# A change to a kernel

A Trainium2 kernel in raw Bass. Each change is traced through the code before it is run; then its result is given, and at the end why.

## The inputs

From the reference program:

~~~python
D_MODEL = 1024
BATCH = 1
SEQ = 1024
DEPTH = 1
HEAD_DIM = 64
RET_HEADS = 8
NSA_Q_HEADS = 8
NSA_KV_HEADS = 2
NSA_GROUP = NSA_Q_HEADS // NSA_KV_HEADS
RET_WIDTH = RET_HEADS * HEAD_DIM
NSA_WIDTH = NSA_Q_HEADS * HEAD_DIM
MIX_WIDTH = RET_WIDTH + NSA_WIDTH
KV_WIDTH = NSA_KV_HEADS * HEAD_DIM
RET_CHUNK = 128
RET_THETA = 10000.0
ROPE_THETA = 500000.0
ROPE_DIM = HEAD_DIM // 4
CMP_BLOCK = 32
CMP_STRIDE = 16
CMP_HIDDEN = 256
SEL_BLOCK = 64
SEL_TOPK = 16
WINDOW = 512
NSA_QBLOCK = 64
N_BRANCH = 3
D_FF = 2816
CONV_WIDTH = 3
PLE_DIM = 256
EPS = 1e-6
IN_SIZES = [RET_WIDTH, RET_WIDTH, RET_WIDTH, RET_WIDTH,
            NSA_WIDTH,
            KV_WIDTH, KV_WIDTH, KV_WIDTH, KV_WIDTH, KV_WIDTH, KV_WIDTH,
            NSA_Q_HEADS * N_BRANCH]
IN_WIDTH = int(sum(IN_SIZES))
IN_SPLITS = [int(v) for v in np.cumsum(IN_SIZES)[:-1]]
kernel_name = 'hymba_retnet_nsa_convffn_ple'
_drawn_inputs = setup_inputs
def setup_inputs(seed: int = 0) -> dict:
    key = jax.random.key(seed)
    ks = jax.random.split(key, 24)
    nrm = lambda k, shape, s: jax.random.normal(k, shape, jnp.float32) * s
    L = DEPTH
    inp = {}
    inp['x'] = nrm(ks[0], (BATCH, SEQ, D_MODEL), 1.0)
    inp['p'] = nrm(ks[1], (DEPTH, BATCH, SEQ, PLE_DIM), 1.0)
    offset = jax.random.randint(ks[2], (BATCH, 1), 0, 4096, dtype=jnp.int32)
    inp['positions'] = offset + jnp.arange(SEQ, dtype=jnp.int32)[None, :]
    inp['norm_mix_w'] = 1.0 + nrm(ks[3], (L, D_MODEL), 0.02)
    inp['w_in'] = nrm(ks[4], (L, D_MODEL, IN_WIDTH), D_MODEL ** -0.5)
    inp['ret_gn_w'] = 1.0 + nrm(ks[5], (L, RET_WIDTH), 0.02)
    inp['cmp_pos'] = nrm(ks[6], (L, CMP_BLOCK, HEAD_DIM), 0.02)
    inp['cmp_k_w1'] = nrm(ks[7], (L, CMP_BLOCK * HEAD_DIM, CMP_HIDDEN), (CMP_BLOCK * HEAD_DIM) ** -0.5)
    inp['cmp_k_w2'] = nrm(ks[8], (L, CMP_HIDDEN, HEAD_DIM), CMP_HIDDEN ** -0.5)
    inp['cmp_v_w1'] = nrm(ks[9], (L, CMP_BLOCK * HEAD_DIM, CMP_HIDDEN), (CMP_BLOCK * HEAD_DIM) ** -0.5)
    inp['cmp_v_w2'] = nrm(ks[10], (L, CMP_HIDDEN, HEAD_DIM), CMP_HIDDEN ** -0.5)
    inp['w_out'] = nrm(ks[11], (L, MIX_WIDTH, D_MODEL), MIX_WIDTH ** -0.5)
    inp['norm_ffn_w'] = 1.0 + nrm(ks[12], (L, D_MODEL), 0.02)
    inp['ffn_w_up'] = nrm(ks[13], (L, D_MODEL, 2 * D_FF), D_MODEL ** -0.5)
    inp['ffn_conv_w'] = nrm(ks[14], (L, CONV_WIDTH, D_FF), CONV_WIDTH ** -0.5)
    inp['ffn_conv_b'] = nrm(ks[15], (L, D_FF), 0.01)
    inp['ffn_w_down'] = nrm(ks[16], (L, D_FF, D_MODEL), D_FF ** -0.5)
    inp['ple_w'] = nrm(ks[17], (L, PLE_DIM, D_MODEL), PLE_DIM ** -0.5)
    inp['ple_gate_w'] = nrm(ks[18], (L, D_MODEL, D_MODEL), D_MODEL ** -0.5)
    inp['final_norm_w'] = 1.0 + nrm(ks[19], (D_MODEL,), 0.02)
    return inp
def setup_inputs(seed=0):
    import zlib
    import numpy as np
    out = dict(_drawn_inputs(seed))
    spreads = {}
    factors = {'norm_mix_w': 3.512,
     'ret_gn_w': 6.956,
     'cmp_pos': 57.99,
     'norm_ffn_w': 11.945,
     'ffn_conv_b': 32.301,
     'final_norm_w': 22.845,
     'p': 8.0,
     'ple_w': 8.0,
     'ple_gate_w': 8.0}
    for name, (base, spread) in spreads.items():
        noise = np.random.default_rng([zlib.crc32(name.encode()), seed]).standard_normal(out[name].shape)
        drawn = base * np.exp(spread * noise) if base else spread * noise
        out[name] = __import__('jax').numpy.asarray(drawn.astype(out[name].dtype))
    for name, factor in factors.items():
        out[name] = (out[name] * factor).astype(out[name].dtype)
    return out
~~~

## The kernel

This version passes the check below. Parts that the changes do not touch are left out, as marked.

~~~python
from contextlib import ExitStack
import numpy as np
import concourse.bass as bass
from concourse import mybir
ALU = mybir.AluOpType
ACT = mybir.ActivationFunctionType
AX_X = mybir.AxisListType.X
F32 = mybir.dt.float32
F32R = mybir.dt.float32r
BF16 = mybir.dt.bfloat16
I32 = mybir.dt.int32
P = 128
S = 1024
D = 1024
NT = S // P
NK = D // P
HD = 64
RH = 8
QH = 8
G = 2
RG = QH // G
CMP_BLOCK, CMP_STRIDE, CMP_HID = 32, 16, 256
NCMP = (S - CMP_BLOCK) // CMP_STRIDE + 1
CJ = CMP_BLOCK // 2
# ... lines 25 to 33 left out
CH = 512
CW = [CH] * 6 + [2 * P + 3 * QH]
NCH = len(CW)
ROPE_R, ROPE_N = HD // 2, HD // 8
NA = ROPE_R + ROPE_N
PI_IN = 3.1415925
MAGIC = 1.5 * 2.0 ** 23
DBG = {}
C_ID = 0
# ... lines 43 to 49 left out
C_INV = C_CD + RH
C_HALF = C_INV + NA
C_N = C_HALF + NT
# ... lines 53 to 69 left out
    for at, half, theta in ((0, ROPE_R, 10000.0), (ROPE_R, ROPE_N, 500000.0)):
# ... lines 71 to 81 left out
class Region:
    def __init__(self, nc, at):
        self.nc, self.at = nc, at
    def put(self, name, shape, dt):
        size = {BF16: 2}.get(dt, 4) * int(np.prod(shape[1:]))
        t = self.nc.alloc_sbuf_tensor_at(name, shape, dt, offset=self.at)
        self.at += (size + 127) // 128 * 128
        return t
def build(nc, xt, x, pt, pos, cst_d, wmix_d, wffn_d, gnw, w_in, cpos, ck_w1, ck_w2, cv_w1, cv_w2,
          w_out, w_up, conv_d, w_down, ple_w, ple_gw, fnw, out):
    proj_d = nc.dram_tensor("proj_d", [S, 6 * CH + 2 * P], F32, **DBG).ap()
    reto_d = nc.dram_tensor("reto_d", [S, RH * HD], F32, **DBG).ap()
    ctx = ExitStack()
    with ctx:
        def sem(name):
            return ctx.enter_context(nc.semaphore(name))
        def sems(name, n):
            return [sem(f"{name}{i}") for i in range(n)]
        ps = ctx.enter_context(nc.psum_tensor("ps", [P, 8, 512], F32))
        base = Region(nc, 16512 + 64)
        cst = base.put("cst", [P, C_N], F32)
        ident_r = base.put("ident_r", [P, P], F32R)
# ... lines 104 to 107 left out
        ident_f = cst[:, C_ID:C_ID + P]
        diag_b, far_b = masks_b[:, 0:P], masks_b[:, P:2 * P]
        cmp_b = masks_b[:, 2 * P:].rearrange("p (t n) -> p t n", t=NT)
        START = base.at
        r1 = Region(nc, START)
        xth = r1.put("xth", [P, NK, S], F32R)
        xtl = r1.put("xtl", [P, NK, S], F32R)
# ... lines 115 to 126 stand in the diff
        ret_at = r1.at
        r = Region(nc, ret_at)
        rin = r.put("rin", [P, 4, CH], F32)
        q2_at = r.at
# ... lines 131 to 135 left out
        vh_at = r.at
# ... lines 137 to 143 left out
        stl = r.put("stl", [P, 4, P], F32R)
        stf = r.put("stf", [P, RH, HD], F32)
# ... lines 146 to 151 stand in the diff
        gst = r.put("gst", [P, 4, RH], F32)
        r = Region(nc, ret_at)
        xraw = r.put("xraw", [P, NK, S], F32)
        xsq = r.put("xsq", [P, 2, CH], F32)
        xacc = r.put("xacc", [P, S], F32)
        assert r.at <= r1.at + 44 * 1024
        r = Region(nc, ret_at)
# ... lines 159 to 166 left out
        a = Region(nc, START)
        nsah = a.put("nsah", [P, 4, S], F32R)
        nsal = a.put("nsal", [P, 4, S], F32R)
        reth = a.put("reth", [P, 4, S], F32R)
        retl = a.put("retl", [P, 4, S], F32R)
        OUT_AT = a.at
# ... lines 173 to 182 stand in the diff
        NPT = 2
        pth = a.put("pth", [P, NPT, 512], F32R)
# ... lines 185 to 211 stand in the diff
        NOW = NK
        OW_PLACE = (3, 4, 5, 0, 1, 2, 6, 7)
        owh, owl, owraw = [], [], []
        for i in range(NOW):
            o = Region(nc, LATE_AT + OW_PLACE[i] * 8 * CH * 2)
            owh.append(o.put(f"owh{i}", [P, 2, CH], F32R))
            owraw.append(nc.alloc_sbuf_tensor_at(f"owraw{i}", [P, 2, CH], F32, offset=o.at))
# ... lines 219 to 223 left out
        htl = f.put("htl", [P, NK, S], F32R)
        assert f.at == OUT_AT
        f = Region(nc, LATE_AT)
# ... lines 227 to 229 left out
        WD_AT = f.at
# ... lines 231 to 239 stand in the diff
        ffh = f.put("ffh", [P, 2, S], F32R)
        ffl = f.put("ffl", [P, 2, S], F32R)
        assert f.at >= OW_END
# ... lines 243 to 284 left out
        xt_in, w_in_s = sems("xt_in", NK), sems("w_in", RR)
        cst_r = sem("cst_r")
        xh_done, sq_done, xl_done = sem("xh_done"), sem("sq_done"), sem("xl_done")
        acc_done, ss_done, ms_done, rstd_done = sem("acc_done"), sem("ss_done"), sem("ms_done"), sem("rstd_done")
        red_done, sin_done = sem("red_done"), sem("sin_done")
        wh_done, wl_done, w_used = sem("wh_done"), sem("wl_done"), sem("w_used")
        pj_done, act_ev, dve_rd, dve_st = sem("pj_done"), sem("act_ev"), sem("dve_rd"), sem("dve_st")
# ... lines 292 to 298 left out
        tq_done, tk_done, qt_done, ks_done, kx_done = sem("tq_done"), sem("tk_done"), sem("qt_done"), sem("ks_done"), sem("kx_done")
        sc_done, sd_done, sth_done, stl_done = sem("sc_done"), sem("sd_done"), sem("sth_done"), sem("stl_done")
        cr_done, kv_done, in_done = sem("cr_done"), sem("kv_done"), sem("in_done")
        st_done, sh_done, sl_done = sem("st_done"), sem("sh_done"), sem("sl_done")
        oread, osub_done, osq_done, var_done, orstd_done, oout_done = (
            sem("oread"), sem("osub_done"), sem("osq_done"), sem("var_done"), sem("orstd_done"), sem("oout_done"))
        reto_s = sem("reto_s")
        NS = NCH * NT
# ... lines 307 to 309 left out
        def act_steps(s):
            return sum(u // NT in ACT_CH for u in range(s))
        def copy_steps(s):
            return sum(u // NT in (4, 5) for u in range(s))
        def stored(eng, s):
            eng.wait_ge(store_s[s % NST], 16 * (s // NST + 1))
# ... lines 316 to 331 left out
        def ret_slots(s, k, table):
            m = s * NK + k - RET0
            for r in (m // RSLOTS - 1, m // RSLOTS):
# ... lines 335 to 346 stand in the diff
        qk_done, nb_done, exp_done, norm_done, pv_done = (
            sem("qk_done"), sem("nb_done"), sem("exp_done"), sem("norm_done"), sem("pv_done"))
        swap_done, csum_done, nsah_done, nsal_done = sem("swap_done"), sem("csum_done"), sem("nsah_done"), sem("nsal_done")
        h_in, wfb_in = sem("h_in"), sem("wfb_in")
# ... lines 351 to 353 left out
        wu_in, wd_in, taps_in = sems("wu_in", 2), sem("wd_in"), sems("taps_in", 2)
        wuh_done, wul_done, wdh_done, wdl_done = sem("wuh_done"), sem("wul_done"), sem("wdh_done"), sem("wdl_done")
        up_g, up_v, gate_ev, tap_done, conv_done, silu_done = (
            sem("up_g"), sem("up_v"), sem("gate_ev"), sem("tap_done"), sem("conv_done"), sem("silu_done"))
# ... lines 358 to 364 stand in the diff
        frs_done, fin_done = sem("frs_done"), sem("fin_done")
        out_s = sems("out_s", 2)
        NV = NT * G
# ... lines 368 to 440 left out
        def bc(ap, shape):
            return ap.to_broadcast(shape)
        block = ctx.enter_context(nc.Block())
        @block.sync
        def _(sp):
# ... lines 446 to 452 left out
            def load_x(half, k):
                if half:
                    sp.wait_ge(xt_in[k], 16)
                tok = slice(half * CH, (half + 1) * CH)
                sp.dma_start(xraw[:, k, tok], xt[k * P:(k + 1) * P, tok]).then_inc(xt_in[k], 16)
# ... lines 458 to 467 left out
            for k in range(3, NK):
# ... lines 469 to 471 left out
                if k == 4:
                    sp.dma_start(cst[:], cst_d).then_inc(cst_in, 16)
            for k in range(NK):
                load_x(1, k)
# ... lines 476 to 498 stand in the diff
                t, g_ = divmod(v, G)
                at = 4 * CH + g_ * RG * HD
                sp.dma_start(aqr[:, v % 2], proj_d[t * P:(t + 1) * P, at:at + RG * HD]).then_inc(aqr_in[v % 2], 16)
            def load_ret(t):
# ... lines 503 to 509 stand in the diff
            def load_ow(i):
                half, k = divmod(2 * i, NK)
                sp.dma_start(owraw[i][:], w_out[k * P:(k + 2) * P, half * CH:(half + 1) * CH].rearrange("(a p) n -> p a n", p=P)) \
                    .then_inc(xt_in[i], 16)
            sp.wait_ge(tr_full, turns_of["turn_p", NV - 2, len(key_tiles(NV - 2)) - 1] + 1)
            for i in range(3):
                load_ow(i)
            sp.wait_ge(qk_done, 2 * RG * NV)
            sp.dma_start(h[:], x.rearrange("(t p) d -> p t d", p=P)).then_inc(h_in, 16)
# ... lines 519 to 524 stand in the diff
                    if first:
                        sp.wait_ge(exp_done, 2 * RG * NV)
# ... lines 527 to 537 left out
                sp.dma_start(taps[:, u], conv_d[bass.ds(f, 1)].rearrange("o p n -> p (o n)")).then_inc(taps_in[u], 16)
# ... lines 539 to 543 left out
            sp.dma_start(pwraw[:], ple_w.rearrange("(k p) n -> p k n", p=P)).then_inc(pw_in, 16)
# ... lines 545 to 617 left out
        def _(act):
# ... lines 619 to 644 left out
            def evac(s):
# ... lines 646 to 652 left out
                src, dst, by = ps[:, proj_bank(s), :], stage[:, s % NST, :], rstd[:, t:t + 1]
# ... lines 654 to 689 left out
            def qt_copy(r, f):
# ... lines 691 to 696 left out
                nc.scalar.activation(qt[:].rearrange("p a d -> p (a d)"), ps[:, 2, :], ACT.Copy).then_inc(qt_done, 1)
            def kx_copy(r, f):
                n = 2 * r + f
                act.wait_ge(ks_done, n + 1)
# ... lines 701 to 703 left out
                nc.scalar.activation(kx[0:HD], ks[HD:P].bitcast(F32), ACT.Copy).then_inc(kx_done, 1)
            def st_high(r, f):
                n = 2 * r + f
                act.wait_ge(sd_done, n + 1)
                if n:
                    act.wait_ge(in_done, n)
                nc.scalar.activation(sth[:], sd[:], ACT.Copy).then_inc(sth_done, 1)
            def state_high(r):
                if r == NT - 1:
                    return
                act.wait_ge(st_done, r + 1)
                if r:
                    act.wait_ge(cr_done, 2 * r)
                nc.scalar.activation(sh[:], stf[:], ACT.Copy).then_inc(sh_done, 1)
# ... lines 718 to 723 stand in the diff
                     41: [(o_square, ())]}
            for s in range(NS + 1):
                for k in range(NK):
                    if k == 0 and s >= 1:
                        evac(s - 1)
# ... lines 729 to 760 stand in the diff
                if v:
                    act.wait_ge(tr_full, turns_of["turn_q", v - 1] + 1)
                nc.scalar.activation(aq2[:, :, 0], aqr[:, v % 2].rearrange("p (r d) -> p r d", r=RG), ACT.Copy,
                                     scale=SCALE).then_inc(aqh_done, 1)
            def q_turned(st):
                v = st[1]
                act.wait_ge(tr_full, turns_of[st] + 1)
                if v >= 2:
                    act.wait_ge(qk_done, 2 * RG * (v - 1))
                nc.scalar.activation(aqt[:, v % 2], ps[:, turn_bank(st), :], ACT.Copy).then_inc(tr_h, 1)
            def exponentials(v, i):
                n, t = 2 * RG * v + i, v // G
                r_, br = divmod(i, 2)
# ... lines 774 to 788 left out
            def p_high(st):
# ... lines 790 to 795 left out
                nc.scalar.activation(to, ps[0:w, turn_bank(st), :], ACT.Copy).then_inc(tr_h, 1)
            def ret_high(st):
                t = st[1]
                act.wait_ge(tr_full, turns_of[st] + 1)
                nc.scalar.activation(reth[:, :, t * P:(t + 1) * P], ps[:, turn_bank(st), :].rearrange("p (k n) -> p k n", k=4),
                                     ACT.Copy).then_inc(tr_h, 1)
            def ow_high(i):
                ow_in(act, i)
                nc.scalar.activation(owh[i][:], owraw[i][:], ACT.Copy).then_inc(owh_done, 1)
            def swap(st):
# ... lines 806 to 810 left out
                c_ = comb[:, 0].rearrange("p (a n) -> p a n", a=2)
                nc.scalar.activation(c_[0:HD], o_[HD:P, :, 0], ACT.Copy)
                nc.scalar.activation(c_[HD:P], o_[0:HD, :, 1], ACT.Copy).then_inc(swap_done, 1)
            def nsa_high(st):
                v = st[1]
                t, g_ = divmod(v, G)
# ... lines 817 to 824 stand in the diff
                     "sum": swap, "combine": nsa_high}.get(st[0], skip)(st)
                if n < 2 * RG * NV:
                    exponentials(*divmod(n, 2 * RG))
# ... lines 828 to 834 left out
            def ht_high(t):
                for q in range(2):
                    e = 2 * t + q
                    act.wait_ge(ht_full, e + 1)
                    nc.scalar.activation(hth[:, 4 * q:4 * q + 4, t * P:(t + 1) * P],
                                         ps[:, ht_bank(e), :].rearrange("p (k n) -> p k n", k=4), ACT.Copy).then_inc(ht_h, 1)
            def wu_high(f, u, first):
                for i in range(2):
# ... lines 843 to 845 left out
                    nc.scalar.activation(wuh[u][:, i * 4:i * 4 + 4], wuraw[:, i], ACT.Copy).then_inc(wuh_done, 1)
# ... lines 847 to 868 left out
            def ffn_act(f, u, q, first, last=False):
# ... lines 870 to 883 left out
                nc.scalar.activation(act_[:], gate[:, 2:S + 2], ACT.Identity, scale=taps[:, u, 2:3],
                                     bias=taps[:, u, 3:4]).then_inc(tap_done, 1)
# ... lines 886 to 935 left out
        def _(pe):
# ... lines 937 to 941 left out
            def transpose_r(out, in_):
                return nc.tensor.transpose(out.bitcast(F32R), in_, ident_r[:])
# ... lines 944 to 1016 left out
            def state_sum(r, hd):
                if r == NT - 1:
                    return
                if hd == 0:
                    pe.wait_ge(kdl_done, r + 1)
                    pe.wait_ge(vl_done, r + 1)
                    if r:
                        pe.wait_ge(st_done, r)
# ... lines 1025 to 1029 left out
            def intra(r, f, i):
                if i == 0:
                    pe.wait_ge(stl_done, 2 * r + f + 1)
                    pe.wait_ge(vl_done, r + 1)
                    if f == 0 and r:
                        pe.wait_ge(oread, r)
                hd = 4 * f + i
# ... lines 1037 to 1042 stand in the diff
                    table[13 * f + at].append((fn, (f,)))
                for at, fn in ((9, scores), (11, cross)):
# ... lines 1045 to 1048 left out
            for hd, at in enumerate((6, 7, 8, 13, 14, 19, 20, 21)):
# ... lines 1050 to 1063 left out
            pe.wait_ge(cst_r, 1)
            for s in range(NT, NS):
# ... lines 1066 to 1112 stand in the diff
                    if turn_list[n][0] == "turn_q" or whole(turn_list[n]):
                        pe.wait_ge(tr_h, n + 1)
# ... lines 1115 to 1149 left out
            def p_turn(st):
                v, j = st[1:]
                br, _, at, w = key_tiles(v)[j]
                pe.wait_ge(norm_done, 2 * RG * (v + 1) - (br == 0))
# ... lines 1154 to 1157 left out
            def pv(st):
                v, j = st[1:]
                tiles = key_tiles(v)
                br, kt, _, w = tiles[j]
                turn, g_ = ("turn_p", v, j), v % G
                at = place_of[turn]
                if whole(turn):
                    pe.wait_ge(tr_h, turns_of[turn] + 1)
                else:
# ... lines 1167 to 1172 stand in the diff
                if whole(turn):
                    mm = nc.tensor.matmul(out_, vals.bitcast(F32), ptw[0:w, at], start=first, stop=last)
# ... lines 1175 to 1178 left out
            def ret_turn(st):
                t = st[1]
                pe.wait_ge(aro_in[t % 2], 16 * (t // 2 + 1))
                turn_free(st)
# ... lines 1183 to 1189 stand in the diff
                    {"turn_q": q_turn, "turn_p": p_turn, "output": pv, "turn_ret": ret_turn}.get(st[0], skip)(st)
                if n + 1 < 2 * RG * NV:
                    qk(*divmod(n + 1, 2 * RG))
            def out_product(n, k):
                t, half = UNITS[n]
                tok = slice(t * P, (t + 1) * P)
# ... lines 1196 to 1351 left out
        def _(dve):
# ... lines 1353 to 1434 left out
            def evac(s):
# ... lines 1436 to 1443 left out
                src, dst = ps[:, proj_bank(s), :], stage[:, s % NST, :]
# ... lines 1445 to 1526 left out
            def o_var(r):
                dve.wait_ge(osq_done, r + 1)
                chain(nc.vector.reduce_sum(gst[:, 0], osq[:], AX_X))
                nc.vector.tensor_scalar(gst[:, 2], gst[:, 0], 1.0 / HD, EPS, ALU.mult, ALU.add).then_inc(var_done, 1)
            def o_out(r):
                dve.wait_ge(orstd_done, r + 1)
                dve.wait_ge(rin_s[3], 16 * (r + 1))
                if r:
                    dve.wait_ge(reto_s, 16 * r)
# ... lines 1536 to 1544 left out
            for s in range(NS + 1):
                for k in range(NK):
                    if k == 0 and s >= 1:
                        evac(s - 1)
# ... lines 1549 to 1588 stand in the diff
                nc.vector.scalar_tensor_tensor(aq2[:, :, 1], aqr[:, v % 2].rearrange("p (r d) -> p r d", r=RG), SCALE,
                                               aq2[:, :, 0].bitcast(F32), ALU.mult, ALU.subtract).then_inc(aql_done, 1)
            def row_max(v, i):
                n, t, br = 2 * RG * v + i, v // G, i % 2
                dve.wait_ge(qk_done, n + 1)
                m = n % 4
                s_ = ps[:, 2 * br:2 * br + 2, :].rearrange("p a n -> p (a n)")
# ... lines 1596 to 1631 left out
            def ret_low(st):
# ... lines 1633 to 1635 left out
                low(retl[:, :, tok], ps[:, turn_bank(st), :].rearrange("p (k n) -> p k n", k=4), reth[:, :, tok]).then_inc(tr_l, 1)
            def add_parts(st):
                v = st[1]
                dve.wait_ge(swap_done, v + 1)
                if v:
                    dve.wait_ge(nsal_done, v)
                o_ = ps[:, 7, :].rearrange("p (a b n) -> p a b n", a=2, b=2)
                c_ = comb[:].rearrange("p c (a n) -> p c a n", a=2)
                nc.vector.tensor_tensor(c_[0:HD, 1], o_[0:HD, :, 0], c_[0:HD, 0], ALU.add)
                nc.vector.tensor_tensor(c_[HD:P, 1], o_[HD:P, :, 1], c_[HD:P, 0], ALU.add).then_inc(csum_done, 1)
            def nsa_low(st):
                v = st[1]
                t, g_ = divmod(v, G)
                c_ = comb[:].rearrange("p c (a n) -> p c a n", a=2)
                dve.wait_ge(nsah_done, v + 1)
                tok = slice(t * P, (t + 1) * P)
                low(nsal[:, 2 * g_:2 * g_ + 2, tok], c_[:, 1], nsah[:, 2 * g_:2 * g_ + 2, tok]).then_inc(nsal_done, 1)
# ... lines 1653 to 1659 stand in the diff
                due = 0 <= behind < RG * NV
                if n < 2 * RG * NV:
                    row_max(*divmod(n, 2 * RG))
                if n % 2 == 0 and due:
                    guarded = guard_sum(*divmod(behind, RG))
                    inverted = invert_sum(*divmod(behind, RG), guarded)
# ... lines 1666 to 1675 left out
            def stream_ms(t):
                dve.wait_ge(hsq_done, t + 1)
                nc.vector.tensor_scalar(hst[:, 1, t:t + 1], hst[:, 0, t:t + 1], 1.0 / D, EPS, ALU.mult, ALU.add).then_inc(hms_done, 1)
# ... lines 1679 to 1796 left out
def laid_out(i):
# ... lines 1798 to 1810 left out
    return dict(
# ... lines 1812 to 1814 left out
        cv_w1=c(f["cmp_v_w1"][0]), cv_w2=c(f["cmp_v_w2"][0]), w_out=c(f["w_out"][0]), w_up=c(up), conv_d=c(conv),
# ... lines 1816 to 1828 left out
~~~

## The check

Each version is built for the chip and then run in the instruction-level simulator with its race detector on. The run must end, and the outputs must be finite and agree with the reference within bounds. A version can fail by a data race, a semaphore race, a deadlock, NaN or inf, wrong values, a read of memory that it has not written, or a refusal by the build. The simulator fills memory that was never written with NaN and refuses most reads of bytes that still belong to an earlier tile.

## Change 1, to the kernel above

~~~diff
--- before.py
+++ after.py
@@ -115,12 +115,16 @@
         RW, RR = 13, 3
         wh = r1.put("wh", [P, RW, CH], F32R)
         wl = r1.put("wl", [P, RW, CH], F32R)
+        wraw_at = r1.at
         wraw = r1.put("wraw", [P, RR, CH], F32)
         NST = 3
+        stage_at = r1.at
         stage = r1.put("stage", [P, NST, CH], F32)
+        rop_at = r1.at
         ropa = r1.put("ropa", [P, CH], F32)
         ropb = r1.put("ropb", [P, CH], F32)
         tab = r1.put("tab", [P, 4, NT, NA], F32)
+        rstd_at = r1.at
         rstd = r1.put("rstd", [P, NT], F32)
         ms = r1.put("ms", [P, NT], F32)
         gnb = r1.put("gnb", [P, RH * HD], F32)
@@ -146,6 +150,7 @@
         stt = r.put("stt", [P, RH, HD], F32)
         sh = r.put("sh", [P, RH, HD], F32R)
         sl = r.put("sl", [P, RH, HD], F32R)
+        oc_at = r.at
         oc = r.put("oc", [P, RH, HD], F32)
         osq = r.put("osq", [P, RH, HD], F32)
         oout = r.put("oout", [P, RH, HD], F32)
@@ -173,10 +178,8 @@
         aks = a.put("aks", [P, 2, G, S], F32R)
         akx = a.put("akx", [P, 2, G, S], F32R)
         av2 = a.put("av2", [P, 2, NT, G, 2 * HD], F32R)
-        cks = a.put("cks", [P, G * NCMP + 2], F32R)
-        ckx = a.put("ckx", [P, G * NCMP + 2], F32R)
-        cv2 = a.put("cv2", [NCMP, G, 2 * HD], F32R)
         aro = a.put("aro", [P, 2, RH * HD], F32)
+        aqr = a.put("aqr", [P, 2, RG * HD], F32)
         PROB_AT = a.at
         NPR = S + (WIN_T + 1) * P + HD
         prob = a.put("prob", [P, 2, RG, NPR], F32)
@@ -185,27 +188,43 @@
         ptl = a.put("ptl", [P, NPT, 512], F32R)
         NPW = 2
         ptw = a.put("ptw", [P, NPW, 512], F32)
-        aqr = a.put("aqr", [P, 2, RG * HD], F32)
+        comb = a.put("comb", [P, 2, 2 * P], F32)
+        AQ_AT = a.at
         aq2 = a.put("aq2", [P, RG, 2, HD], F32R)
         aqt = a.put("aqt", [P, 2, 512], F32R)
-        comb = a.put("comb", [P, 2, 2 * P], F32)
+        cks = a.put("cks", [P, G * NCMP + 2], F32R)
+        ckx = a.put("ckx", [P, G * NCMP + 2], F32R)
+        cv2 = a.put("cv2", [NCMP, G, 2 * HD], F32R)
         mx = a.put("mx", [P, 4, 2], F32)
         nb = a.put("nb", [P, 4, 2], F32)
         den = a.put("den", [P, 4, 3], F32)
         rd = a.put("rd", [P, 4, 3], F32)
         assert a.at <= 229344, a.at
-        kraw = nc.alloc_sbuf_tensor_at("kraw", [P, NT, 4, P], F32, offset=q2_at)
+        NPAIR = S // P // 2
         vraw = nc.alloc_sbuf_tensor_at("vraw", [P, NT, 2, P], F32, offset=ret_at)
-        assert q2_at + NT * 4 * P * 4 <= vh_at and ret_at + NT * 2 * P * 4 <= q2_at
-        b = Region(nc, q2_at + NT * 4 * P * 4)
-        kspl = b.put("kspl", [P, 2, NT, G, 2, HD], F32R)
-        b = Region(nc, START)
-        cw1 = b.put("cw1", [P, 2, CJ, CMP_HID], F32)
-        cb = b.put("cb", [P, 2, CJ, G * NCMP], F32)
+        assert ret_at + NT * 2 * P * 4 <= q2_at
+        b = Region(nc, q2_at)
+        ksraw = b.put("ksraw", [P, NT, 2, P], F32)
+        cvraw = nc.alloc_sbuf_tensor_at("cvraw", [P, 2, NPAIR, G, 2, HD], F32, offset=b.at)
+        kspl = b.put("kspl", [P, 2, NT, G, 3, HD], F32R)
+        assert b.at <= AQ_AT and b.at <= oc_at
+        xw = nc.alloc_sbuf_tensor_at("xw", [P, 2 * NK, S], F32, offset=START)
+        KTW = 2 * HD + 2
+        b = Region(nc, rop_at)
+        kT = b.put("kT", [P, 2, 8, KTW], F32)
+        assert b.at <= rstd_at
+        b = Region(nc, wraw_at + 2 * RG * HD * 4)
         chidT = b.put("chidT", [P, 2, 2, G * NCMP], F32)
         cw2 = b.put("cw2", [P, 2, 2, HD], F32)
         cposb = b.put("cposb", [P, CJ], F32)
-        c2 = b.put("c2", [G * NCMP, 2 * HD], F32R)
+        hb = b.put("hb", [P, 2, 2], F32)
+        warm = b.put("warm", [P, 2], F32)
+        assert b.at <= stage_at
+        c2 = nc.alloc_sbuf_tensor_at("c2", [G * NCMP, 3 * HD], F32R, offset=rop_at + 8448)
+        assert rop_at + 8448 + 3 * HD * 4 <= rstd_at
+        def cw1(i, j, half):
+            at = j % 2 * CMP_HID + half * P
+            return xw[:, i * NK + j // 2, at:at + P]
         o = Region(nc, OUT_AT)
         h = o.put("h", [P, NT, D], F32)
         LATE_AT = o.at
@@ -231,9 +250,9 @@
         wdraw = f.put("wdraw", [P, D], F32)
         wdh = f.put("wdh", [P, 2, D], F32R)
         wdl = f.put("wdl", [P, 2, D], F32R)
-        taps = f.put("taps", [P, 2, 4], F32)
         GATE_AT = f.at
         gate = f.put("gate", [P, S + 2], F32)
+        taps = f.put("taps", [P, 2, 4], F32)
         act_ = f.put("act_", [P, S], F32)
         FFA_AT = f.at
         ffa = f.put("ffa", [P, S], F32)
@@ -335,12 +354,18 @@
                 if 0 <= r < NT:
                     for fn, args in table.get(m - RSLOTS * r, ()):
                         fn(r, *args)
-        kraw_in, vraw_in, cpos_in, comp_in = sem("kraw_in"), sem("vraw_in"), sem("cpos_in"), sems("comp_in", 2)
-        kt_done, cb_done, hid_done, gelu_done = sem("kt_done"), sem("cb_done"), sem("hid_done"), sem("gelu_done")
+        cvraw_in, ksraw_in, vraw_in, cpos_in, comp_in = sem("cvraw_in"), sem("ksraw_in"), sem("vraw_in"), sem("cpos_in"), sems("comp_in", 2)
+        kt_done, hid_done, gelu_done = sem("kt_done"), sem("hid_done"), sem("gelu_done")
+        kT_done, KT0, pos_done, POS0, hb_done, HB0 = xh_done, 2 * NK, ss_done, 2, sin_done, 2
         ck_done, ckh_done, ckl_done, ckt_done, cks_done, ckx_done = (
             sem("ck_done"), sem("ckh_done"), sem("ckl_done"), sem("ckt_done"), sem("cks_done"), sem("ckx_done"))
-        kh_done, kl_done, kk_done, aks_done, akx_done, akx2_done = (
-            sem("kh_done"), sem("kl_done"), sem("kk_done"), sem("aks_done"), sem("akx_done"), sem("akx2_done"))
+        cv_done, CV0, cvh_done, CVH0, cvl_done, CVL0 = acc_done, 2 * NK, xl_done, 2 * NK, rstd_done, 2
+        kh_done, khx_done, kl_done, kk_done, aks_done, akx_done = (
+            sem("kh_done"), sem("khx_done"), sem("kl_done"), sem("kk_done"), sem("aks_done"), sem("akx_done"))
+        KT_STEP = NS - 2
+        KSTEPS = [(br, g_, q4) for br in range(2) for g_ in range(G) for q4 in range(2)]
+        def kk_bank(e):
+            return 2 if e % 2 == 0 else 5
         aqr_in, aro_in = sems("aqr_in", 2), sems("aro_in", 2)
         aqh_done, aql_done = sem("aqh_done"), sem("aql_done")
         tr_full, tr_h, tr_l = sem("tr_full"), sem("tr_h"), sem("tr_l")
@@ -358,7 +383,7 @@
         ffa_done, ffh_done, ffl_done, dn_done, dn_add = sem("ffa_done"), sem("ffh_done"), sem("ffl_done"), sem("dn_done"), sem("dn_add")
         conv_mid = sem("conv_mid")
         gwh_done, gwl_done = sem("gwh_done"), sem("gwl_done")
-        pw_in, pe_in, PART0, gw_in, GW0 = comp_in[0], comp_in[1], 32, xt_in, 48
+        pw_in, pe_in, PART0, gw_in, GW0 = comp_in[0], comp_in[1], 48, xt_in, 48
         gt_full, gt_h, gt_l = sem("gt_full"), sem("gt_h"), sem("gt_l")
         pg_done, sig_done, pmul_done, pg_add = sem("pg_done"), sem("sig_done"), sem("pmul_done"), sem("pg_add")
         fsq_done, FSQ0, fms_done, FMS0 = sq_done, 2 * NK, ms_done, 2
@@ -476,23 +501,31 @@
             sp.dma_start(gnb[:], gnw.partition_broadcast(P)).then_inc(cst_in, 16)
             for j in range(NK, NCH * NK):
                 load_slice(j)
-            sp.wait_ge(tk_done, 2 * NT)
-            sp.wait_ge(tq_done, 2 * NT)
+            sp.wait_ge(wl_done, NCH * NK)
+            sp.dma_start(cposb[:], cpos).then_inc(cpos_in, 16)
+            for i in range(2):
+                sp.dma_start(cw2[:, i], (ck_w2, cv_w2)[i].rearrange("(j p) n -> p j n", p=P)).then_inc(comp_in[i], 16)
             sp.wait_ge(kd_done, NT)
             sp.wait_ge(kv_done, NT - 1)
             for s in range(6 * NT - NST, 6 * NT):
                 stored(sp, s)
-            part = lambda c, n: proj_d[:, c * CH:c * CH + n * P].rearrange("(t p) (a c) -> p t a c", p=P, a=n)
-            sp.dma_start(kraw[:], part(5, 4)).then_inc(kraw_in, 16)
-            sp.wait_ge(pj_done, NS)
-            sp.dma_start(cposb[:], cpos).then_inc(cpos_in, 16)
-            for i in range(2):
-                sp.dma_start(cw1[:, i], (ck_w1, cv_w1)[i].rearrange("(j p) n -> p j n", p=P)).then_inc(comp_in[i], 16)
-                sp.dma_start(cw2[:, i], (ck_w2, cv_w2)[i].rearrange("(j p) n -> p j n", p=P)).then_inc(comp_in[i], 16)
-            for s in range(NS - NST, NS):
-                stored(sp, s)
-            sp.wait_ge(reto_s, 16 * NT)
-            sp.dma_start(vraw[:], part(6, 2)).then_inc(vraw_in, 16)
+            for i, col in enumerate((0, 3)):
+                at = 5 * CH + col * P
+                for g_ in range(G):
+                    for b_ in range(2):
+                        src = proj_d[:, at + g_ * HD:at + (g_ + 1) * HD].rearrange("(t p b) d -> b p t d", p=P, b=2)[b_]
+                        sp.dma_start(cvraw[:, i, :, g_, b_], src).then_inc(cvraw_in, 16)
+            def load_cw1(i):
+                for b_ in range(2):
+                    sp.dma_start(xw[:, i * NK:(i + 1) * NK, b_ * CMP_HID:(b_ + 1) * CMP_HID],
+                                 (ck_w1, cv_w1)[i].rearrange("(r b p) n -> b p r n", p=P, b=2)[b_]).then_inc(comp_in[i], 16)
+            part = lambda c, at, n: proj_d[:, c * CH + at * P:c * CH + (at + n) * P].rearrange("(t p) (a c) -> p t a c", p=P, a=n)
+            sp.wait_ge(pj_done, 6 * NT + NT // 2)
+            load_cw1(0)
+            sp.wait_ge(tk_done, 2 * NT)
+            sp.wait_ge(tq_done, 2 * NT)
+            sp.dma_start(ksraw[:], part(5, 1, 2)).then_inc(ksraw_in, 16)
+            load_cw1(1)
             def load_q(v):
                 if v >= 2:
                     sp.wait_ge(aql_done, v - 1)
@@ -503,7 +536,14 @@
                 if t >= 2:
                     sp.wait_ge(tr_full, turns_of["turn_ret", t - 2] + 1)
                 sp.dma_start(aro[:, t % 2], reto_d[t * P:(t + 1) * P, :]).then_inc(aro_in[t % 2], 16)
-            for v in range(NV):
+            load_q(0)
+            load_q(1)
+            for s in range(NS - NST, NS):
+                stored(sp, s)
+            sp.wait_ge(reto_s, 16 * NT)
+            sp.dma_start(vraw[:], part(6, 0, 2)).then_inc(vraw_in, 16)
+            load_ret(0)
+            for v in range(2, NV):
                 load_q(v)
                 if v % 2 == 0:
                     load_ret(v // 2)
@@ -519,6 +559,7 @@
             sp.wait_ge(pv_done, len(outs_of))
             for i in range(3, NOW):
                 load_ow(i)
+            sp.wait_ge(nsal_done, NV)
             sp.dma_start(wfb[:], wffn_d.partition_broadcast(P)).then_inc(wfb_in, 16)
             def ffn_load(f, u, q, first):
                 for i in range(2):
@@ -718,6 +759,12 @@
             def o_square(r):
                 act.wait_ge(osub_done, r + 1)
                 nc.scalar.activation(osq[:], oc[:], ACT.Square).then_inc(osq_done, 1)
+            def kT_copy(i):
+                act.wait_ge(kt_done, i + 1)
+                for g_ in range(G):
+                    ins = nc.scalar.activation(kT[:, i, :, g_ * HD:(g_ + 1) * HD],
+                                               ps[:, 2 + 2 * i + g_, :].rearrange("p (m b) -> p b m", b=8), ACT.Copy)
+                ins.then_inc(kT_done, 1)
             table = {0: [(q_high, ())], 1: [(k_high, ())], 2: [(v_high, ())], 3: [(kd_high, ())],
                      5: [(qt_copy, (0,))], 7: [(kx_copy, (0,))], 12: [(st_high, (0,))],
                      18: [(qt_copy, (1,))], 20: [(kx_copy, (1,))], 24: [(st_high, (1,))], 26: [(state_high, ())],
@@ -729,32 +776,28 @@
                     if s < NS and (j := slice_at(s, k)) is not None:
                         split_w(j)
                     ret_slots(s, k, table)
+                    if s == KT_STEP and k in (1, 5):
+                        kT_copy(k // 4)
             act.wait_ge(in_done, 2 * NT)
-            act.wait_ge(kraw_in, 16)
+            act.wait_ge(ksraw_in, 16)
             gd = lambda ap: ap.rearrange("p t (g d) -> p t g d", g=G)
             for i in range(2):
-                nc.scalar.activation(kspl[:, i, :, :, 0], gd(kraw[:, :, 1 + i]), ACT.Copy).then_inc(kh_done, 1)
-            for e in range(8):
-                br, g_, q4 = e // 4, e // 2 % 2, e % 2
+                nc.scalar.activation(kspl[:, i, :, :, 0], gd(ksraw[:, :, i]), ACT.Copy).then_inc(kh_done, 1)
+            for i in range(2):
+                nc.scalar.activation(kspl[:, i, :, :, 2], gd(ksraw[:, :, i]), ACT.Copy).then_inc(khx_done, 1)
+            nc.scalar.activation(warm[:, 0:1], cst[:, C_HALF:C_HALF + 1], ACT.Gelu_apprx_tanh)
+            def gelu(i):
+                act.wait_ge(hb_done, HB0 + i + 1)
+                for half in range(2):
+                    at = half * (KTW - 1)
+                    src = ps[:, 6 + i, at:at + 2 * HD].rearrange("p (g n) -> p g n", g=G)[:, :, 0:NCMP]
+                    ins = nc.scalar.activation(chidT[:, i, half].rearrange("p (g n) -> p g n", g=G), src, ACT.Gelu_apprx_tanh,
+                                               bias=hb[:, i, half:half + 1])
+                ins.then_inc(gelu_done, 1)
+            def k_copy(e):
+                br, g_, q4 = KSTEPS[e]
                 act.wait_ge(kk_done, e + 1)
-                nc.scalar.activation(aks[:, br, g_, q4 * 512:(q4 + 1) * 512], ps[:, 4 + e % 2, :], ACT.Copy).then_inc(aks_done, 1)
-                act.wait_ge(aks_done, e + 1)
-                nc.scalar.activation(akx[HD:P, br, g_, q4 * 512:(q4 + 1) * 512],
-                                     aks[0:HD, br, g_, q4 * 512:(q4 + 1) * 512].bitcast(F32), ACT.Copy).then_inc(akx_done, 1)
-            act.wait_ge(vraw_in, 16)
-            for i in range(2):
-                nc.scalar.activation(av2[:, i, :, :, 0:HD], gd(vraw[:, :, i]), ACT.Copy).then_inc(kh_done, 1)
-            for i in range(2):
-                act.wait_ge(hid_done, i + 1)
-                nc.scalar.activation(chidT[:, i].rearrange("p b n -> p (b n)"), ps[:, 6 + i, 0:2 * G * NCMP], ACT.Gelu_apprx_tanh) \
-                    .then_inc(gelu_done, 1)
-            act.wait_ge(ck_done, 1)
-            nc.scalar.activation(c2[:, 0:HD], ps[0:G * NCMP, 1, 0:HD], ACT.Copy)
-            nc.scalar.activation(cv2[:, :, 0:HD], ps[0:NCMP, 1, P:2 * P].rearrange("p (g d) -> p g d", g=G), ACT.Copy) \
-                .then_inc(ckh_done, 1)
-            act.wait_ge(cks_done, 1)
-            nc.scalar.activation(ckx[HD:P], cks[0:HD].bitcast(F32), ACT.Copy)
-            nc.scalar.activation(ckx[0:HD], cks[HD:P].bitcast(F32), ACT.Copy).then_inc(ckx_done, 1)
+                nc.scalar.activation(aks[:, br, g_, q4 * 512:(q4 + 1) * 512], ps[:, kk_bank(e), :], ACT.Copy).then_inc(aks_done, 1)
             def q_split_high(st):
                 v = st[1]
                 act.wait_ge(aqr_in[v % 2], 16 * (v // 2 + 1))
@@ -817,8 +860,28 @@
                 act.wait_ge(csum_done, v + 1)
                 nc.scalar.activation(nsah[:, 2 * g_:2 * g_ + 2, t * P:(t + 1) * P],
                                      comb[:, 1].rearrange("p (a n) -> p a n", a=2), ACT.Copy).then_inc(nsah_done, 1)
+            gelu(0)
+            act.wait_ge(ck_done, 1)
+            for part in (0, 2):
+                ins = nc.scalar.activation(c2[:, part * HD:(part + 1) * HD], ps[0:G * NCMP, 1, 0:HD], ACT.Copy)
+            ins.then_inc(ckh_done, 1)
             q_split_high(("split_q", 0))
+            act.wait_ge(vraw_in, 16)
+            for i in range(2):
+                nc.scalar.activation(av2[:, i, :, :, 0:HD], gd(vraw[:, :, i]), ACT.Copy).then_inc(kh_done, 1)
+            gelu(1)
+            nc.scalar.activation(warm[:, 1:2], cst[:, C_HALF:C_HALF + 1], ACT.Exp)
+            act.wait_ge(ckt_done, 1)
+            nc.scalar.activation(ckx[:, 0:G * NCMP], ps[:, 4, 0:G * NCMP], ACT.Copy).then_inc(ckx_done, 1)
+            for e in range(5):
+                k_copy(e)
+            act.wait_ge(cv_done, CV0 + 1)
+            nc.scalar.activation(cv2[:, :, 0:HD], ps[0:NCMP, 1, P:2 * P].rearrange("p (g d) -> p g d", g=G), ACT.Copy) \
+                .then_inc(cvh_done, 1)
+            k_copy(5)
             q_turned(("turn_q", 0))
+            for e in range(6, 8):
+                k_copy(e)
             for n, slot in enumerate(slots):
                 for st in slot:
                     {"split_q": q_split_high, "turn_q": q_turned, "turn_p": p_high, "turn_ret": ret_high,
@@ -1037,6 +1100,20 @@
                 _, mm = product(ps[:, 7, hd * HD:(hd + 1) * HD], (sth[:, i], stl[:, i]), (vh[:, hd], vl[:, hd]), True, True)
                 if i == 3:
                     mm.then_inc(in_done, 1)
+            def transpose_f(out, in_, n=P):
+                return nc.tensor.transpose(out, in_, ident_f[0:n, 0:n])
+            def turn_kc(i):
+                if i == 0:
+                    pe.wait_ge(qt_done, 2 * NT)
+                    pe.wait_ge(ks_done, 2 * NT)
+                else:
+                    pe.wait_ge(sd_done, 2 * NT)
+                    pe.wait_ge(st_done, NT - 1)
+                pe.wait_ge(cvraw_in, 128)
+                for g_ in range(G):
+                    for q in range(NPAIR):
+                        mm = transpose_f(ps[:, 2 + 2 * i + g_, q * P:(q + 1) * P], cvraw[:, i, q, g_].rearrange("p b d -> p (b d)"))
+                mm.then_inc(kt_done, 1)
             table = {m: [] for m in range(RSLOTS)}
             for f in range(2):
                 for at, fn in ((4, turn_q), (5, turn_k)):
@@ -1066,47 +1143,54 @@
                 for k in range(NK):
                     project(s, k)
                     ret_slots(s, k, table)
-            def transpose_f(out, in_, n=P):
-                return nc.tensor.transpose(out, in_, ident_f[0:n, 0:n])
-            pe.wait_ge(kraw_in, 16)
-            pe.wait_ge(act_ev, act_steps(NS))
-            pe.wait_ge(oread, NT)
-            for i, col in enumerate((0, 3)):
-                for t in range(NT):
-                    mm = transpose_f(ps[:, 2 * i + t // 4, t % 4 * P:(t % 4 + 1) * P], kraw[:, t, col])
-                mm.then_inc(kt_done, 1)
-            for e in range(8):
-                br, g_, q4 = e // 4, e // 2 % 2, e % 2
-                pe.wait_ge(kl_done, 1 + br)
+                    if s == KT_STEP and k in (0, 4):
+                        turn_kc(k // 4)
+            def compress(i, half):
+                if half == 0:
+                    pe.wait_ge(comp_in[i], 48)
+                    pe.wait_ge(kT_done, KT0 + i + 1)
+                for j in range(CJ):
+                    at = j // 8
+                    mm = nc.tensor.matmul(ps[:, 6 + i, half * (KTW - 1):(half + 1) * (KTW - 1)], cw1(i, j, half),
+                                          kT[:, i, j % 8, at:at + KTW - 1], start=(j == 0), stop=(j == CJ - 1))
+                if half:
+                    mm.then_inc(hid_done, 1)
+            def k_turn(e):
+                br, g_, q4 = KSTEPS[e]
+                pe.wait_ge(kl_done, br + 1)
+                pe.wait_ge(khx_done, br + 1)
                 if e >= 2:
                     pe.wait_ge(aks_done, e - 1)
-                for i in range(4):
-                    mm = transpose_r(ps[:, 4 + e % 2, i * P:(i + 1) * P],
-                                     kspl[:, br, 4 * q4 + i, g_].rearrange("p a d -> p (a d)"))
+                    pe.wait_ge(akx_done, e - 1)
+                for x in range(2):
+                    for i in range(4):
+                        mm = transpose_r(ps[:, kk_bank(e) + x, i * P:(i + 1) * P],
+                                         kspl[:, br, 4 * q4 + i, g_, x:x + 2].rearrange("p a d -> p (a d)"))
                 mm.then_inc(kk_done, 1)
-            for i in range(2):
-                pe.wait_ge(comp_in[i], 32)
-                pe.wait_ge(cb_done, i + 1)
-                for half in range(2):
-                    for j in range(CJ):
-                        mm = nc.tensor.matmul(ps[:, 6 + i, half * G * NCMP:(half + 1) * G * NCMP],
-                                              cw1[:, i, j, half * P:(half + 1) * P], cb[:, i, j],
-                                              start=(j == 0), stop=(j == CJ - 1))
-                mm.then_inc(hid_done, 1)
+            pe.wait_ge(oread, NT)
+            pe.wait_ge(pos_done, POS0 + 1)
+            compress(0, 0)
+            compress(0, 1)
+            compress(1, 0)
+            pe.wait_ge(act_ev, act_steps(NS))
+            pe.wait_ge(gelu_done, 1)
+            for j in range(2):
+                mm = nc.tensor.matmul(ps[0:G * NCMP, 1, 0:HD], chidT[:, 0, j], cw2[:, 0, j], start=(j == 0), stop=(j == 1))
+            mm.then_inc(ck_done, 1)
+            compress(1, 1)
+            pe.wait_ge(ckl_done, 1)
+            for x in range(2):
+                mm = nc.tensor.transpose(ps[:, 4 * x, 0:G * NCMP].bitcast(F32R), c2[:, x * HD:(x + 2) * HD],
+                                         ident_r[0:G * NCMP, 0:G * NCMP])
+            mm.then_inc(ckt_done, 1)
+            for e in range(4):
+                k_turn(e)
             pe.wait_ge(gelu_done, 2)
-            for j in range(2):
-                nc.tensor.matmul(ps[0:G * NCMP, 1, 0:HD], chidT[:, 0, j], cw2[:, 0, j], start=(j == 0), stop=(j == 1))
             for g_ in range(G):
                 for j in range(2):
                     mm = nc.tensor.matmul(ps[0:NCMP, 1, P + g_ * HD:P + (g_ + 1) * HD],
                                           chidT[:, 1, j, g_ * NCMP:(g_ + 1) * NCMP], cw2[:, 1, j], start=(j == 0), stop=(j == 1))
-            mm.then_inc(ck_done, 1)
-            pe.wait_ge(ckl_done, 1)
-            nc.tensor.transpose(ps[:, 2, 0:G * NCMP].bitcast(F32R), c2[:], ident_r[0:G * NCMP, 0:G * NCMP]).then_inc(ckt_done, 1)
-            pe.wait_ge(ckx_done, 1)
-            pe.wait_ge(akx_done, 8)
-            pe.wait_ge(akx2_done, 8)
-            pe.wait_ge(kl_done, 4)
+            mm.then_inc(cv_done, 1)
             def turn_free(st):
                 n = turns_of[st] - NTR
                 if n >= 0:
@@ -1167,6 +1251,9 @@
                     pe.wait_ge(tr_l, low_of(turns_of[turn] + 1))
                 if j == 0 and v:
                     pe.wait_ge(csum_done, v)
+                elif j == 0:
+                    pe.wait_ge(kl_done, 4)
+                    pe.wait_ge(cvl_done, CVL0 + 1)
                 vals = cv2[:, g_] if br == 2 else av2[:, br, kt, g_]
                 out_ = ps[:, 7, :]
                 first, last = j == 0, j == len(tiles) - 1
@@ -1183,7 +1270,15 @@
                 for k in range(4):
                     mm = transpose_f(ps[:, turn_bank(st), k * P:(k + 1) * P], aro[:, t % 2, k * P:(k + 1) * P])
                 mm.then_inc(tr_full, 1)
+            for e in range(4, 6):
+                k_turn(e)
+            pe.wait_ge(ckx_done, 1)
             q_turn(("turn_q", 0))
+            for e in range(6, 8):
+                k_turn(e)
+            pe.wait_ge(cks_done, 1)
+            pe.wait_ge(aks_done, 8)
+            pe.wait_ge(akx_done, 8)
             qk(0, 0)
             for n, slot in enumerate(slots):
                 for st in slot:
@@ -1549,40 +1644,25 @@
                     if s < NS and (j := slice_at(s, k)) is not None:
                         split_w(j)
                     ret_slots(s, k, table)
+                    if s == 6 * NT + 3 and k == 0:
+                        dve.wait_ge(cpos_in, 16)
+                        for i in range(2):
+                            ins = nc.vector.tensor_copy(kT[:, i, :, 2 * HD:], cposb[:].rearrange("p (b j) -> p j b", b=2))
+                        ins.then_inc(pos_done, 1)
             def low(out_, full, high):
                 return nc.vector.tensor_tensor(out_, full, high.bitcast(F32), ALU.subtract)
-            dve.wait_ge(kraw_in, 16)
             gd = lambda ap: ap.rearrange("p t (g d) -> p t g d", g=G)
             for i in range(2):
                 dve.wait_ge(kh_done, i + 1)
-                low(kspl[:, i, :, :, 1], gd(kraw[:, :, 1 + i]), kspl[:, i, :, :, 0]).then_inc(kl_done, 1)
-            dve.wait_ge(cpos_in, 16)
-            for i in range(2):
-                dve.wait_ge(kt_done, i + 1)
-                for g_ in range(G):
-                    src = ps[g_ * HD:(g_ + 1) * HD, 2 * i:2 * i + 2, :].rearrange("p a (m b c) -> p (a m) b c", b=8, c=2)
-                    for par in range(2):
-                        for q in range(2):
-                            half = slice(par * HD, (par + 1) * HD)
-                            ins = nc.vector.tensor_tensor(
-                                cb[half, i, q * 8:(q + 1) * 8, g_ * NCMP:(g_ + 1) * NCMP],
-                                src[:, q:q + NCMP, :, par].rearrange("p m b -> p b m"),
-                                bc(cposb[half, q * 8:(q + 1) * 8].rearrange("p (b o) -> p b o", o=1), [HD, 8, NCMP]), ALU.add)
-                ins.then_inc(cb_done, 1)
-            for e in range(8):
-                br, g_, q4 = e // 4, e // 2 % 2, e % 2
-                dve.wait_ge(aks_done, e + 1)
-                nc.vector.tensor_copy(akx[0:HD, br, g_, q4 * 512:(q4 + 1) * 512],
-                                      aks[HD:P, br, g_, q4 * 512:(q4 + 1) * 512].bitcast(F32)).then_inc(akx2_done, 1)
-            for i in range(2):
-                dve.wait_ge(kh_done, 3 + i)
-                low(av2[:, i, :, :, HD:], gd(vraw[:, :, i]), av2[:, i, :, :, 0:HD]).then_inc(kl_done, 1)
-            dve.wait_ge(ckh_done, 1)
-            low(c2[:, HD:], ps[0:G * NCMP, 1, 0:HD], c2[:, 0:HD])
-            low(cv2[:, :, HD:], ps[0:NCMP, 1, P:2 * P].rearrange("p (g d) -> p g d", g=G), cv2[:, :, 0:HD]).then_inc(ckl_done, 1)
-            dve.wait_ge(ckt_done, 1)
-            nc.vector.memset(cks[:, G * NCMP:].bitcast(F32), 0.0)
-            nc.vector.tensor_copy(cks[:, 0:G * NCMP], ps[:, 2, 0:G * NCMP]).then_inc(cks_done, 1)
+                low(kspl[:, i, :, :, 1], gd(ksraw[:, :, i]), kspl[:, i, :, :, 0]).then_inc(kl_done, 1)
+            def hidden_bias(i):
+                dve.wait_ge(hid_done, i + 1)
+                src = ps[:, 6 + i, 0:2 * (KTW - 1)].rearrange("p (b n) -> p b n", b=2)[:, :, KTW - 2]
+                nc.vector.tensor_copy(hb[:, i], src).then_inc(hb_done, 1)
+            def k_swapped(e):
+                br, g_, q4 = KSTEPS[e]
+                dve.wait_ge(kk_done, e + 1)
+                nc.vector.tensor_copy(akx[:, br, g_, q4 * 512:(q4 + 1) * 512], ps[:, kk_bank(e) + 1, :]).then_inc(akx_done, 1)
             def q_split_low(st):
                 v = st[1]
                 dve.wait_ge(aqh_done, v + 1)
@@ -1653,7 +1733,24 @@
             def ow_low(i):
                 dve.wait_ge(owh_done, i + 1)
                 low(owl[i][:], owraw[i][:], owh[i][:]).then_inc(owl_done, 1)
+            hidden_bias(0)
+            dve.wait_ge(ckh_done, 1)
+            low(c2[:, HD:2 * HD], ps[0:G * NCMP, 1, 0:HD], c2[:, 0:HD]).then_inc(ckl_done, 1)
             q_split_low(("split_q", 0))
+            for i in range(2):
+                dve.wait_ge(kh_done, 3 + i)
+                low(av2[:, i, :, :, HD:], gd(vraw[:, :, i]), av2[:, i, :, :, 0:HD]).then_inc(kl_done, 1)
+            hidden_bias(1)
+            dve.wait_ge(ckt_done, 1)
+            for c_ in (cks, ckx):
+                nc.vector.memset(c_[:, G * NCMP:].bitcast(F32), 0.0)
+            nc.vector.tensor_copy(cks[:, 0:G * NCMP], ps[:, 0, 0:G * NCMP]).then_inc(cks_done, 1)
+            for e in range(5):
+                k_swapped(e)
+            dve.wait_ge(cvh_done, CVH0 + 1)
+            low(cv2[:, :, HD:], ps[0:NCMP, 1, P:2 * P].rearrange("p (g d) -> p g d", g=G), cv2[:, :, 0:HD]).then_inc(cvl_done, 1)
+            for e in range(5, 8):
+                k_swapped(e)
             for n, slot in enumerate(slots):
                 lows = [st for st in slot if st[0] in ("turn_p", "turn_ret") and not whole(st)]
                 behind = n // 2 - 1
~~~

### Trace

1. Hunks, in order.
- Layout: offsets named. `cks`/`ckx`/`cv2` move behind `aqt`; `aqr` moves to just before `prob`, `comb` to just before `aq2`. New `ksraw`, `cvraw`, three-part `kspl`, `xw`, `kT`, `hb`, `warm`; `chidT`/`cw2`/`cposb` go into `wraw`, `c2` behind `kT`.
- `taps` goes after `gate`.
- Semaphores: `kT_done`, `pos_done`, `hb_done`, `cv_done`, `cvh_done`, `cvl_done` reuse old ones with bases; PART0 is 48.
- SP: new load order, `cw1` into `xw`, and a `nsal_done` wait before `wfb`.
- ACT: `kT_copy` in step 54, Gelu with bias, interleaved copies.
- PE: `turn_kc`, `compress`, `k_turn` on banks 2/3 and 5/6, late waits.
- DVE: position columns at s=51, `hidden_bias`, `k_swapped`.

2. Space, relative to START. `xth`/`xtl` take 0–65536, `wh` to 92160, `wl` to 118784, `wraw` to 124928, `stage` to 131072. `ropa`, `ropb` and `tab` run to 140288, which is `rstd_at`. `gnb` ends at 142592, which is `ret_at`. In `a`: `aks` 65536, `akx` 81920, `av2` 98304, `aro` 114688, `aqr` 118784, `prob` 120832. `prob` keeps its old address, because 512+512+1024 bytes left and 2048 came. The total of `a` is unchanged.
   The `wraw` tenants start at 120832: 2048+1024+128+128+128=3456, ending at 124288, below `stage_at`. `kT` is 2·8·130·4=8320, below 8448; 8448+768=9216 ends exactly at `rstd_at`. `kspl` ends at `q2_at`+8192+24576=+32768, the old end; `oc_at` rests on left-out sizes.

3. Does `cposb`/`cw2` overwrite a live `wraw`? `sp.wait_ge(wl_done, NCH * NK)` is all 56 low parts, each of which needs its high part, so both readers are done. The same wait covers `load_q(0)` into `aqr`.

4. Does `load_cw1` overwrite live x? `xw[:, i*NK.., 0:512]` is tokens 0–511 of `xth` (i=0) or `xtl` (i=1). `pj_done >= 52` means steps 48–51, tiles 0–3 of the last chunk, are finished; steps 52–55 read tokens 512–1023. The bytes are disjoint.

5. Indices. `cvraw` holds token 256t+2p+b, so its transpose gives partition (b,d) and pair 128q+p. `kT_copy` splits the pair as 8m+b. For j, block n needs pair 8n+j, that is m=n+j//8, row j%8: `kT[:, i, j%8, at:at+129]`. With j=0, columns 0–128; with j=8, columns 1–129, whose last is position column 129. `cposb` as "(b j)" gives those two columns. The group-seam column is not used: `[:, :, 0:NCMP]`. The bias sits at column 128 of each 129, as `KTW - 2` reads. `cw1(i,j,half)` matches "(r b p)" with j=2r+b. Every column read has a writer, in `kT_copy` or the position copy.

6. Is the high/low swap the same? `kspl` is high, low, high; x=0 gives high over low, x=1 low over high: what the two cross-partition copies used to make. `c2` has parts 0 and 2 high and part 1 low, giving `cks` from bank 0 and `ckx` from bank 4. The tail columns 126:128 are zeroed for both.

7. Is `kspl` over `cvraw` a hazard? ACT writes `kspl` only after its loop, in which `kT_copy(1)` waited for `kt_done` 2; PE had read all of `cvraw`. DVE's part follows `kh_done`. Ordered.
   And `cvraw` over retention operands? It lands at `q2_at`+8192 to +16384 after `kd_done` NT and `kv_done` NT-1, without the former `tq_done`/`tk_done`, which now guard only `ksraw` in the first 8192. The buffers' lines 131–135 are left out; the split fits q and k first, decayed k behind, but is not shown.

8. `kT` over `ropa`/`ropb`/`tab`. DVE writes the position columns at s=51; rope steps end with chunk 5, step 47, evacuated at s=48 in DVE's queue. ACT's part comes through `kt_done`, hence `cvraw_in` and the stores of steps up to 47. The rope body is left out.

9. PSUM. `turn_kc(0)` uses banks 2, 3 after `qt_done` and `ks_done` 16; `turn_kc(1)` banks 4, 5 after `sd_done` 16 and `st_done` 7. `compress` uses 6 and 7 after `oread` 8. One bank holds two column groups, but half 0 is complete before half 1 clears bits. The Trainium skill's PSUM page says `first_mm` clears the bank's bits and leaves data, so half 0 survives.
   Bank 1: `ck` waits `act_ev`; the value product follows `ckl_done`, so neither reader is on bank 1 then. `k_turn(1)` takes 5, 6 after `kT_done` 18 and `gelu_done` 1; `k_turn(2)` waits both `aks_done` and `akx_done`. `q_turn` follows `ckx_done`. `qk` into 0, 1 follows `cks_done` and `akx_done` 8; the last `k_swapped` stands behind the `cv2` low part in DVE's queue, and that part waited `cvh_done`. VectorE is strict FIFO on the TensorE page.

10. `prob` over `vraw`, `chidT`, `c2`, `kT`. The old `kl_done` 4 wait moved to the first `pv`. Can an exponential overwrite `vraw` while DVE reads it? Both `av2` lows precede `k_swapped(0)` on DVE, so `akx_done` 8 and then `qk` cover them. `chidT` is read before `cv_done`, which ACT awaits.

11. Retention's last output store reads `oout`. `cks`, `ckx`, `cv2`, `aqt` may lie over it; ACT writes them after `vraw_in`, which SP issued after `reto_s`, and DVE writes `cks` after `kh_done` 3, also behind it. `aq2` is written earlier, after `hb_done`, when DVE has finished `o_out`; whether it lies over `sl`, `oc`, not `oout`, rests on left-out sizes.

12. Deadlock walk. ACT: gelu(0), c2, split_q, `av2`, gelu(1), ckx, copies 0–4, cv2, 5, q_turned, 6–7. PE: `k_turn(3)` needs `aks_done` 2, which ACT gives after ckx, and ckx needs only `ckt_done`, earlier on PE. ACT's copy 4 needs `k_turn(4)`; PE passes `gelu_done` 2 and sets `cv_done` first. DVE's `k_swapped(4)` likewise. `k_turn(6)` needs `akx_done` 5, which precedes DVE's cv2 wait. No cycle. `turn_kc` in step 54 needs PE to have issued every last-round turn and score by then; RET0 and RSLOTS are left out.

13. Counts: `comp_in` 16+32=48, `cvraw_in` 8·16=128. `kT_done`/`cv_done`/`cvh_done` start at 16, the others at 2; old totals of `xh_done` and kin are left out. Later: `wfb` and the FFN loads stand behind `nsal_done` NV, covering the moved `comb`; `owraw` 3 onward, over `aqr`, waits `pv_done`. `load_ret(0)` stands before a loop from v=2, which loads 1–7.

14. Forecast. No printed line yields a fault. Riskiest is `cw1` into x still being projected, closed by `sp.wait_ge(pj_done, 6 * NT + NT // 2)`. What remains is unseen: retention layout, slot timing at step 54, semaphore bases. A pass is expected; a race is the next likeliest.

Verdict before the run: it passes the check (chance of passing: 70 in 100).

### Result

The version passed the check. It also gave the right result on a Trainium2 chip.

## Why change 1 passed

A near version failed with a data race:

~~~text
RaceCondition: Single-core race (core 0)
WRITE(wfb_175) without proper synchronization with prior op READ(comb_112) which is DVE instruction #1236, but this WRITE is only synchronized with DVE instructions through #1234. The current op is SDMA packets on HWDGE queue of SP (qSPDynamicHW) engines 0,1,2,3,4,5,6,7,8,9,10,11,12,13,14,15 (#126 on engine 0).
Prior Instruction I-12766 : DVE TensorTensor wait:S[nsal_done]>=15 out=[dt.float32@comb_112_set+256:[[512, 64], [1, 256]]] in=[dt.float32@ps_set+3584:[[4096, 64], [256, 2], [1, 128]], dt.float32@comb_112_set:[[512, 64], [1, 256]]] op=AluOpType.add 
[cut]
~~~

From that version to this one:

~~~diff
--- before.py
+++ after.py
@@ -560,4 +560,5 @@
             for i in range(3, NOW):
                 load_ow(i)
+            sp.wait_ge(nsal_done, NV)
             sp.dma_start(wfb[:], wffn_d.partition_broadcast(P)).then_inc(wfb_in, 16)
             def ffn_load(f, u, q, first):
~~~

The easiest place to break was the moved `comb`. It now stands before `aq2`, and by the message SP's load of `wfb` writes bytes of it. The printed line that keeps it right is `sp.wait_ge(nsal_done, NV)`, directly before `sp.dma_start(wfb[:], ...)`.

The near version lacks only that line. Its load was ordered by `pv_done`, which tells SP that the last output product is finished. `comb` is still used afterwards: `swap` fills it, `add_parts` adds, `nsa_high` reads it, and `nsa_low` reads it last and raises `nsal_done`.

The message names the pair: the write of `wfb_175` against DVE instruction #1236, an add reading `comb_112`, with the write synchronized only through #1234. That add waits `nsal_done` >= 15, so it belongs to v = 15, the last of NV = 16. `nsal_done` 16 comes only after it, and after the ACT read through `nsah_done`.

The deciding rule comes from the message: a DMA write must be ordered after every engine's last read of those bytes, and a wait on another engine's earlier step does not give that. In the earlier passing kernel `comb` stood after `aqt`; likely that place kept it clear of `wfb`, whose address is left out. The given version passed the check and was right on the chip; no chip run of the near one is shown.

The trace in hindsight. Step 13 decided it: "`wfb` and the FFN loads stand behind `nsal_done` NV, covering the moved `comb`" is the line whose removal raced. Step 14 ranked the `cw1` load as riskiest instead; that load is closed by `pj_done` 52, as step 4 has it. 

Steps 2, 7, 8, 11, 12 and 13 lean in part on left-out lines: the `oc_at` sizes, the retention buffers, the rope body, RET0 and RSLOTS, and the old totals of reused semaphores. Step 11's "over `sl`, `oc`, not `oout`" is a guess at sizes. The pass settles these doubts for the checker as a whole, and the chip's right result agrees, though neither shows which address lies where.

To carry over. When a layout change moves a scratch buffer, find which later DMA load now covers its bytes, and check that the issuing queue waits on the buffer's last reader rather than on the product that feeds it.
